# A change to a kernel

A Trainium2 kernel in raw Bass. Each change is traced through the code before it is run; then its result is given, and at the end why.

## The inputs

From the reference program:

~~~python
D_MODEL = 2048
BATCH = 1
SEQ = 256
DEPTH = 2
N_META = 16
HEAD_DIM = 64
SSM_WIDTH = D_MODEL // 2
SSM_GROUP = 16
SSM_GROUPS = SSM_WIDTH // SSM_GROUP
SSM_STATE = 64
FOX_WIDTH = D_MODEL // 4
FOX_HEADS = FOX_WIDTH // HEAD_DIM
DSA_WIDTH = D_MODEL - SSM_WIDTH - FOX_WIDTH
DSA_HEADS = DSA_WIDTH // HEAD_DIM
KV_RANK = D_MODEL // 16
IDX_HEADS = 16
IDX_DIM = 64
TOPK_MAX = 256
ROPE_THETA = 500000.0
ROT_DIM = HEAD_DIM // 4
D_FF = 11 * D_MODEL // 4
CONV_WIDTH = 3
Q_BLOCK = 128
LN_EPS = 1e-5
RMS_EPS = 1e-6
NEG_INF = -1e30
DT_MIN = 0.001
DT_MAX = 0.1
ALPHA = (2.0 * DEPTH) ** 0.25
BETA = (8.0 * DEPTH) ** -0.25
IN_SPLITS = (SSM_WIDTH, FOX_WIDTH, FOX_WIDTH, FOX_WIDTH, FOX_HEADS, DSA_WIDTH, KV_RANK,
             IDX_HEADS * IDX_DIM, IDX_DIM, IDX_HEADS)
IN_WIDTH = sum(IN_SPLITS)
SPLIT_POINTS = tuple(int(s) for s in np.cumsum(IN_SPLITS)[:-1])
GROUP_SPLIT_POINTS = (SSM_WIDTH, SSM_WIDTH + FOX_WIDTH)
kernel_name = 'hybrid_s5_fox_dsa_trunk'
~~~

The reference program's inputs, by name, type and shape:

~~~text
x: float32 [1, 256, 2048]
meta_tokens: float32 [16, 2048]
ln_in_g: float32 [2048]
ln_in_b: float32 [2048]
w_in: float32 [2, 2048, 4312]
ssm_lam_re: float32 [2, 64, 64]
ssm_lam_im: float32 [2, 64, 64]
ssm_log_dt: float32 [2, 64]
ssm_b_re: float32 [2, 64, 64, 16]
ssm_b_im: float32 [2, 64, 64, 16]
ssm_c_re: float32 [2, 64, 16, 64]
ssm_c_im: float32 [2, 64, 16, 64]
ssm_d: float32 [2, 1024]
ssm_glu_w: float32 [2, 1024, 1024]
ssm_glu_b: float32 [2, 1024]
fox_f_bias: float32 [2, 8]
kv_norm_g: float32 [2, 128]
w_kv_up: float32 [2, 128, 1024]
mix_norm_g: float32 [2, 2048]
w_out: float32 [2, 2048, 2048]
ln1_g: float32 [2, 2048]
ln1_b: float32 [2, 2048]
w_up: float32 [2, 2048, 11264]
conv_w: float32 [2, 3, 11264]
conv_b: float32 [2, 11264]
w_down: float32 [2, 5632, 2048]
ln2_g: float32 [2, 2048]
ln2_b: float32 [2, 2048]
~~~

## The kernel

This version passes the check below. Parts that the changes do not touch are left out, as marked.

~~~python
from contextlib import ExitStack
import concourse.bass as bass
import numpy as np
from concourse import mybir
F32 = mybir.dt.float32
F32R = mybir.dt.float32r
ALU = mybir.AluOpType
ACT = mybir.ActivationFunctionType
AX_X = mybir.AxisListType.X
P = 128
D_MODEL, SEQ, N_META, DEPTH = 2048, 256, 16, 2
NT = SEQ + N_META
HEAD = 64
# ... lines 14 to 18 left out
D_FF = 11 * D_MODEL // 4
ALPHA = (2.0 * DEPTH) ** 0.25
# ... lines 21 to 24 left out
SCALE = HEAD ** -0.5
TWO_PI_LOW = 6.283185
ROUND = 12582912.0
DT = D_MODEL // P
FT = D_FF // P
UT = SSM_W // P
ST = SSM_W // GROUP * STATE // P
MASK_T = 96
QT = [(s, min(MASK_T, NT - s)) for s in range(0, NT, MASK_T)]
NQ = len(QT)
KB = 4
SLOTS = 4
PHASES = {"in": (15, DT // KB, 1), "glu": (4, UT // KB, 4), "late": (2, DT // KB, 2), "gated": (8, UT // KB, 4),
# ... lines 38 to 42 left out
def first_block(layer, phase):
    names = list(PHASES)
    return layer * BLOCKS_PER_LAYER + sum(PHASES[n][0] * PHASES[n][1] for n in names[:names.index(phase)])
def first_group(layer, phase):
    names = list(PHASES)
    return layer * GROUPS_PER_LAYER + sum(PHASES[n][0] for n in names[:names.index(phase)])
# ... lines 49 to 54 left out
U0, CKV, FFIW, IQ0, FK0, FV0, FQ0, DQ0, IK, PADT = 0, 8, 9, 10, 18, 22, 26, 30, 34, 35
CH = 4
NJ = NT // CH
# ... lines 58 to 73 left out
CHUNKS = DT // 2
PIVOT = 3 * DT // 4
LAST_T0 = (N_META - 2, N_META)
UNITS = 2 * HEADS * NQ
S_BANKS = (4, 5, 3)
V_BANKS = (4, 5, 3, 0, 1, 7)
Y_BANKS = (2, 2, 2, 4, 5, 6)
# ... lines 81 to 92 left out
for _name, _cols in (("ln_in_g", DT), ("ln_in_b", DT), ("ln1_g", DEPTH * DT), ("ln1_b", DEPTH * DT),
                     ("ln2_g", DEPTH * DT), ("ln2_b", DEPTH * DT), ("mix_g", DEPTH * DT),
                     ("conv", DEPTH * FT * 8), ("glu_b", DEPTH * UT),
                     ("d_skip", DEPTH * UT), ("kv_g", DEPTH), ("f_bias", DEPTH),
                     ("lam_re", DEPTH * ST), ("lam_im", DEPTH * ST), ("log_dt", DEPTH * ST)):
# ... lines 98 to 102 left out
def hybrid_trunk(nc, x, stream, consts, params, ssm_b, ssm_c, w_kv, out):
    with ExitStack() as ctx:
# ... lines 105 to 108 left out
        def place(name, shape, dt=F32, at=None):
            size = 4 * int(np.prod(shape[1:]))
            where = cursor["at"] if at is None else at
            t = nc.alloc_sbuf_tensor_at(name, shape, dt, offset=where)
            if at is None:
                cursor["at"] += (size + 31) // 32 * 32
            return t, where + (size + 31) // 32 * 32
        h, _ = place("h", [P, DT, NT])
        x_lo, _ = place("x_lo", [P, DT, NT], F32R, at=base)
        raw, _ = place("raw", [P, SLOTS, KB, 2 * P])
        w_hi, _ = place("w_hi", [P, SLOTS, KB, 2 * P], F32R)
        par, _ = place("par", [P, PARAM_COLS])
        ones, _ = place("ones_p", [P, P])
        rstd, _ = place("rstd", [P, NT])
# ... lines 123 to 130 stand in the diff
        cpar, e = place("cpar", [P, 2, 8], at=e)
        w_lo, e = place("w_lo", [P, SLOTS, KB, 2 * P], F32R, at=e)
        w_lo_end = e
        hsum, _ = place("hsum", [P, 2, NT], at=ffn_end)
        assert e <= nc.sbuf_usable_end, (e, nc.sbuf_usable_end)
        end = nc.sbuf_usable_end
        sq_first, _ = place("sq_first", [P, DT, NT], at=high)
        sq_down, e = place("sq_down", [P, DT, NT], at=w_lo_end)
        assert e <= end, (e, end)
        proj, e = place("proj", [P, 36, NT], at=high)
        kv, e = place("kv", [P, 8, NT], at=e)
        y_lo = [place("gated_lo", [P, UT, NT], F32R, at=e)[0], place("attended_lo", [P, UT, NT], F32R, at=high)[0]]
        in_lo = [place("in_lo_a", [P, SLOTS // 2, KB, 2 * P], F32R, at=e)[0]]
        yssm, e = place("yssm", [P, UT, NT], at=e)
        gated_w = [place(f"gated_w{b}", [P, KB, 2 * P], F32R, at=a)[0] for b, a in enumerate(
            (high + 4 * NT * IQ0, high + 4 * NT * IQ0 + 4 * KB * 2 * P, high + 4 * NT * FV0, e))]
# ... lines 147 to 153 left out
        sq_out, _ = place("sq_out", [P, DT, NT], at=mixer_end)
# ... lines 155 to 166 left out
        y_at = (end - DT * NT * 4) // 32 * 32
        assert e <= y_at and w_lo_end <= y_at
        y_hi, e = place("y_hi", [P, DT, NT], F32R, at=y_at)
# ... lines 170 to 174 left out
        more_lo, e = place("in_lo_b", [P, SLOTS // 2, KB, 2 * P], F32R, at=e)
# ... lines 176 to 191 left out
        ps = ctx.enter_context(nc.psum_tensor("ps", [P, 8, 512], F32))
        def const(name, rows=P, cols=None):
            at, n = CONST[name]
            return cst[0:rows, at:at + (cols or n)]
        def rope_tile(r):
            if r < 9:
                return proj[:, IQ0 + r - 1 if r else IK, :]
# ... lines 199 to 205 left out
        def w_low(phase, slot):
            if phase == "in":
                return in_lo[slot // 2][:, slot % 2, :, :]
            return gated_w[slot][:, :, :] if phase in ("late", "gated", "fox", "out") else w_lo[:, slot, :, :]
        def rope_bank(r):
            return 2 if r >= 12 else 7
        def param(name, at, n=1, rows=P):
            o = PARAM[name][0] + at
            return par[0:rows, o:o + n]
        w_loaded = [sem(f"w_loaded{s}") for s in range(SLOTS)]
        block_used = sem("block_used")
        hi_made, in_lo_made, lo_made = sem("hi_made"), sem("in_lo_made"), sem("lo_made")
        psum_free = sem("psum_free")
# ... lines 219 to 224 left out
        h_made, xhi_made, xlo_made = sem("h_made"), sem("xhi_made"), sem("xlo_made")
        dt_made, freq_made, trig_made, c_made = (sem(n) for n in ("dt_made", "freq_made", "trig_made", "c_made"))
        turns_made, table_made, abs_made, zeroed = (sem(n) for n in ("turns_made", "table_made", "abs_made", "zeroed"))
# ... lines 228 to 243 left out
        yhi_made, ylo_made = sem("yhi_made"), sem("ylo_made")
# ... lines 245 to 250 left out
        def _(sp):
# ... lines 252 to 254 left out
            for b in range(SLOTS):
                sp.dma_start(raw[:, b, :, :], stream[b].rearrange("p (k m) -> p k m", k=KB)).then_inc(w_loaded[b], 16)
            for l in range(DEPTH):
                mixer, gates, ffn = (first_block(l, p) + SLOTS for p in ("in", "glu", "late"))
                end_at = min(first_block(l + 1, "in") + SLOTS, DEPTH * BLOCKS_PER_LAYER)
                for first, last, free, count in ((mixer, gates, in_lo_made, first_low(l, "in")),
                                                 (gates, ffn, block_used, gates - SLOTS),
                                                 (ffn, end_at, lo_made, first_low(l, "late"))):
                    with sp.Fori(0, (last - first) // SLOTS) as it:
                        for b in range(SLOTS):
                            src = stream[bass.ds(it * SLOTS + (first + b), 1), :, :].rearrange("a p (k m) -> p (a k) m", k=KB)
                            sp.wait_ge(free, it * SLOTS + (count + b + 1))
                            sp.dma_start(raw[:, b, :, :], src).then_inc(w_loaded[b], 16)
            for c in range(4):
                sp.wait_ge(h_made, CHUNKS * 2 * DEPTH + 2 * (c + 1))
# ... lines 270 to 272 left out
        def _(pool):
            nc.gpsimd.memset(ones[:, :], 1.0).then_inc(ones_made, 1)
            for l in range(DEPTH):
                if l:
                    pool.wait_ge(mean_made, 2 * l + 1)
                pool.dma_start(cst[:, :], consts).then_inc(mix_loaded, 16)
                pool.dma_start(wkv[:, :], w_kv[l]).then_inc(mix_loaded, 16)
                pool.dma_start(b_st[:, :, :, :, :], ssm_b[l]).then_inc(mix_loaded, 16)
                pool.dma_start(c_st[:, :, :, :, :], ssm_c[l]).then_inc(mix_loaded, 16)
                nc.gpsimd.memset(abp[:, :, :, :, :], 0.0).then_inc(zeroed, 1)
                nc.gpsimd.memset(cap[:, :, :, :, :, :], 0.0).then_inc(zeroed, 1)
# ... lines 284 to 290 stand in the diff
                with pe.Fori(0, groups // body) as it:
                    for g in range(body):
                        pe.wait_ge(psum_free, it * body + g0 + g + 1)
                        for b in range(blocks):
# ... lines 295 to 301 stand in the diff
                                mm = pe.matmul(ps[:, 4, 0:NT], ones[:, :], hsum[:, k, :], start=k == 0, stop=k == 1)
                            mm.then_inc(pivot_made, 1)
            def split_block(phase, slot, b, bank, tiles, rhs, ready=None, t0=0, part=range(KB)):
                lo_w = w_low(phase, slot)
                for kk in part:
                    k = b * KB + kk
                    if ready and k % 2 == 0:
                        pe.wait_ge(*ready(k))
                    hi, lo = (x[:, t0:NT] for x in rhs(k))
                    for j in range(2):
                        acc = ps[:, bank + j, t0:NT]
                        cols = slice(j * P, j * P + P)
                        pe.matmul(acc, lo_w[:, kk, cols], hi, start=k == 0, stop=False)
                        pe.matmul(acc, w_hi[:, slot, kk, cols], lo, start=False, stop=False)
# ... lines 316 to 321 stand in the diff
                for k in range(DT):
                    if k % 4 == 0:
                        pe.wait_ge(x_loaded[k // 4], 16)
                    mm = pe.matmul(ps[:, 4, 0:NT], ones[:, :], h[:, k, :], start=k == 0, stop=k == DT - 1)
                mm.then_inc(mean_made, 1)
                pe.wait_ge(sq_summed, 1)
                for k in range(2):
                    mm = pe.matmul(ps[:, 6, 0:NT], ones[:, :], sq_first[:, k, :], start=k == 0, stop=k == 1)
                mm.then_inc(var_made, 1)
            def layer_norm_sums(n):
                for g in range(PIVOT // 2, 8):
                    pe.wait_ge(centered, norm_base(n) + 4 + g - PIVOT // 2)
                    for k in range(2 * g, 2 * g + 2):
                        mm = pe.matmul(ps[:, 5, 0:NT], ones[:, :], h[:, k, :], start=k == PIVOT, stop=k == DT - 1)
                mm.then_inc(mean_made, 1)
                pe.wait_ge(sq_summed, n + 1)
                for k in range(4):
                    if k == 2:
                        pe.wait_ge(squared, norm_base(n) + 5)
                    tile = squares_of(n)[:, k if k < 2 else DT - 4 + k, :]
                    mm = pe.matmul(ps[:, 6, 0:NT], ones[:, :], tile, start=k == 0, stop=k == 3)
                mm.then_inc(var_made, 1)
            def decay_transposes(l, m):
# ... lines 345 to 347 left out
                for i in range(2 * CH):
                    mm = pe.transpose(ps[:, 4 + i // 4, i % 4 * P:i % 4 * P + P],
                                      abp[:, i // 2, i % 2, :, :].rearrange("p e q -> p (e q)"), const("ident"))
                mm.then_inc(abt_mm, 1)
            def chunk_kernel(l, m):
                pe.wait_ge(cap_made, l * UT + m + 1)
                pe.wait_ge(p_read, l * UT + m + 1)
                for c in range(2):
                    for e in range(4):
                        mm = pe.matmul(ps[32 * e:32 * e + 32, 6, 0:P], abp[:, CH - 1, c, e, :],
                                       cap[:, m % 2, c, e, 0:CH, :].rearrange("p k q -> p (k q)"), start=c == 0, stop=c == 1)
                mm.then_inc(k_mm, 1)
            def chunk_sums(l, m):
# ... lines 361 to 372 left out
                for c in range(2):
                    for s in range(CH):
                        for e in range(4):
                            rows = slice(32 * e, 32 * e + 32)
                            mm = pe.matmul(ps[:, 4 + e, c * NJ:c * NJ + NJ], abt[rows, s, c, :],
                                           proj[rows, U0 + m, s * NJ:s * NJ + NJ], start=s == 0, stop=s == CH - 1)
                mm.then_inc(p_made, 1)
            def chunk_outputs(l, m):
                pe.wait_ge(skip_made, l * UT + m + 1)
                pe.wait_ge(s_made, l * UT + m + 1)
                for k in range(CH):
                    pe.matmul(ps[:, 6, k * NJ:NT], kexp[:, k, :, :].rearrange("p e q -> p (e q)"),
                              proj[:, U0 + m, 0:(CH - k) * NJ], start=k == 0, stop=False)
                for r in range(CH):
                    for c in range(2):
                        for e in range(4):
                            mm = pe.matmul(ps[32 * e:32 * e + 32, 6, r * NJ + 1:r * NJ + NJ], cap[:, m % 2, c, e, r + 1, :],
                                           states[:, e, c, 0:NJ - 1], start=False, stop=r == CH - 1 and c == 1)
                mm.then_inc(y_mm, 1)
            def in_blocks(l, blocks):
                for n in blocks:
                    g, b = n // 4, n % 4
# ... lines 395 to 402 stand in the diff
                    r = ropes[half]
                    if r == 1:
                        pe.wait_ge(ckv_sd, l + 1)
                    elif r == 9:
                        pe.wait_ge(kv_made, 8 * (l + 1))
                    pe.wait_ge(p_read, l * UT + sums_before(step, half))
# ... lines 409 to 416 left out
                if half < len(kvs):
# ... lines 418 to 422 left out
                        pe.wait_ge(kv_made, l * 8 + t)
                    pe.matmul(ps[:, 7, 0:NT], wkv[:, t * P:(t + 1) * P], proj[:, PADT, :],
                              start=True, stop=True).then_inc(kv_mm, 1)
            def late_half(l, n):
                g, b = n // 8, n // 2 % 4
# ... lines 428 to 446 stand in the diff
                    pe.wait_ge(glu_sd, l + 1)
                pe.wait_ge(psum_free, first_group(l, "late") + (r - 13) // 2 + 1 + 2)
                pe.matmul(ps[:, rope_bank(r), 0:NT], const("perm"), rope_tile(r), start=True, stop=True).then_inc(rot_made, 1)
            def scores(l, n):
                kind, hd, q = n // (HEADS * NQ), n // NQ % HEADS, n % NQ
                qs, qn = QT[q]
                ke = qs + qn
                b = slice(64 * (hd % 2), 64 * (hd % 2) + 64)
# ... lines 455 to 457 left out
                if n == 2:
                    pe.wait_ge(psum_free, first_group(l, "late") + 2)
                if kind == 0:
                    pe.matmul(s, proj[b, FQ0 + hd // 2, qs:ke], proj[b, FK0 + hd // 2, 0:ke], start=True, stop=False)
                    pe.matmul(s, sel_r[:, HEADS + hd:HEADS + hd + 1].to_broadcast([P, qn]), cum[:, 0:ke],
                              start=False, stop=False)
                    mm = pe.matmul(s[:, qs:ke], ident_r[0:qn, 0:qn], causal_r[0:qn, 0:qn],
                                   start=False, stop=True)
                else:
                    pe.matmul(s, proj[b, DQ0 + hd // 2, qs:ke], kv[b, hd // 2, 0:ke], start=True, stop=False)
                    mm = pe.matmul(s, ident_r[0:qn, 0:qn], dsa_bias[0:qn, q, 0:ke], start=False, stop=True)
                mm.then_inc(score_made, 1)
            def prob_transposes(l, n):
# ... lines 471 to 475 left out
                for c in range(q + 1):
                    ks, kn = QT[c]
                    at = (q - c) * MASK_T
                    mm = pe.transpose(ps[0:kn, 6, at:at + qn], probs[0:qn, n % 3, ks:ks + kn], const("ident", qn, qn))
                mm.then_inc(ptr_made, 1)
            def weighted_values(l, n):
# ... lines 482 to 486 left out
                for c in range(q + 1):
                    ks, kn = QT[c]
                    mm = pe.matmul(ps[0:qn, 7, 0:HEAD], pt[0:kn, n % 2, q - c, 0:qn],
                                   v_tok[0:kn, kind, c, hd * HEAD:hd * HEAD + HEAD], start=c == 0, stop=c == q)
                mm.then_inc(o_made, 1)
            def transpose_values(l):
                for n in range(2 * NQ):
# ... lines 494 to 496 left out
                    for t in range(4):
                        src = proj[:, FV0 + t, ks:ks + kn] if n < NQ else kv[:, 4 + t, ks:ks + kn]
                        mm = pe.transpose(ps[0:kn, V_BANKS[n], t * P:t * P + P], src, const("ident"))
                    mm.then_inc(vt_made, 1)
            def index_scores(l, n):
                j, q = n // NQ, n % NQ
                qs, qn = QT[q]
                b = slice(64 * (j % 2), 64 * (j % 2) + 64)
                if n >= 4:
                    pe.wait_ge(idx_relu, l * 48 + n - 3)
                pe.matmul(ps[0:qn, 4 + n % 4, 0:qs + qn], proj[b, IQ0 + j // 2, qs:qs + qn],
                          proj[b, IK, 0:qs + qn], start=True, stop=True).then_inc(idx_mm, 1)
            def gate_half(l, i):
                g, n, part = i // 4, i // 2, i % 2
                if i % 4 == 0:
                    pe.wait_ge(psum_free, first_group(l, "glu") + g + 1)
                if part == 0:
                    pe.wait_ge(w_loaded[n % SLOTS], ((first_block(l, "glu") + n) // SLOTS + 1) * 16)
                for kk in range(2 * part, 2 * part + 2):
                    for j in range(2):
                        k = n % 2 * KB + kk
                        mm = pe.matmul(ps[:, 2 * (g % 2) + j, 0:NT], raw[:, n % SLOTS, kk, j * P:j * P + P],
                                       proj[:, U0 + k, :], start=k == 0, stop=k == UT - 1)
                if part:
                    mm.then_inc(block_used, 1)
            def output_transposes(l, kind, q):
# ... lines 523 to 527 left out
                for t in range(4):
                    mm = pe.transpose(ps[:, Y_BANKS[n], t * MASK_T:t * MASK_T + qn],
                                      y_tok[0:qn, kind, q, t * P:t * P + P], const("ident", qn, qn))
                mm.then_inc(yt_mm, 1)
            pe.wait_ge(ones_made, 1)
            first_norm_sums()
            for l in range(DEPTH):
                ln = 2 * l + 1
                in_blocks(l, range(4))
                pe.wait_ge(mix_loaded, 64 * (l + 1))
                for step in range(STEPS):
                    m = step // 2
                    pe.wait_ge(psum_free, first_group(l, "in") + groups_before(step - 1) + 2)
                    side_products(l, step, 0)
                    if step % 2 == 0:
                        in_blocks(l, blocks_at(step, 0) + blocks_at(step, 1))
                        if 1 <= m <= UT:
                            chunk_outputs(l, m - 1)
# ... lines 546 to 557 left out
                pe.wait_ge(psum_free, first_group(l, "in") + GROUPS_IN + 2)
                pe.wait_ge(y_read, UT * (l + 1))
                for q, (qs, qn) in enumerate(QT):
                    mm = pe.transpose(ps[0:qn, 6, 32 * q:32 * q + 24], proj[0:24, FFIW, qs:qs + qn], const("ident", 24, 24))
                mm.then_inc(iwt_made, 1)
# ... lines 563 to 575 left out
                for n in range(UNITS + 3):
# ... lines 577 to 583 left out
                    elif n < UNITS:
# ... lines 585 to 591 left out
                    if n == GATE_NORM:
                        pe.wait_ge(glu_summed, l + 1)
                        for j in range(2):
                            mm = pe.matmul(ps[:, 2, 0:NT], ones[:, :], gate_sq[:, 6 + j, :], start=j == 0, stop=j == 1)
                        mm.then_inc(glu_ms, 1)
                    if n in (FOX_NORM + 8, FOX_NORM + 10, FOX_NORM + 12):
                        output_transposes(l, 0, (n - FOX_NORM - 8) // 2)
                for n in range(4):
                    fox_block(l, n)
                for q in range(NQ):
# ... lines 602 to 613 stand in the diff
        def _(act):
            def cast(l, phase, n, loop=0):
                b = first_block(l, phase) + n
                slot = b % SLOTS
                act.wait_ge(w_loaded[slot], loop * (16 // SLOTS) + (b // SLOTS + 1) * 16)
                if b >= SLOTS:
                    act.wait_ge(block_used, loop + (b - SLOTS + 1))
                act.activation(w_hi[:, slot, :, :], raw[:, slot, :, :], ACT.Copy).then_inc(hi_made, 1)
            def layer_norm(n, gain, shift):
                if n == 0:
# ... lines 624 to 627 left out
                    act.activation(rstd[:, :], ps[:, 6, 0:NT], ACT.Sqrt, bias=LN_EPS, scale=1.0 / D_MODEL).then_inc(dev_made, 1)
# ... lines 629 to 632 left out
                for c in range(CHUNKS):
                    act.wait_ge(scaled, CHUNKS * n + c + 1)
                    for k in range(2 * c, 2 * c + 2):
                        last = act.activation(h[:, k, :], h[:, k, :], ACT.Identity, bias=param(shift[0], shift[1] + k),
                                              scale=param(gain[0], gain[1] + k))
                    last.then_inc(h_made, 1)
                    if n < 2 * DEPTH:
                        act.wait_ge(h_made, CHUNKS * n + c + 1)
                        act.activation(x_hi[:, 2 * c:2 * c + 2, :], h[:, 2 * c:2 * c + 2, :], ACT.Copy).then_inc(xhi_made, 1)
# ... lines 642 to 645 left out
            for n in range(SLOTS):
# ... lines 647 to 649 left out
            for l in range(DEPTH):
# ... lines 651 to 657 left out
                act.activation(flat[2], angle[:, :, :], ACT.Sin, scale=TWO_PI_LOW).then_inc(trig_made, 1)
                act.activation(flat[3], flat[1], ACT.Sin, bias=HALF_PI, scale=-TWO_PI_LOW).then_inc(trig_made, 1)
                def read_group(g):
                    act.wait_ge(block_used, first_block(l, "in") + 4 * (g + 1))
                    bank = 2 * (g % 2)
                    dst, src = proj[:, 2 * g:2 * g + 2, :], ps[:, bank:bank + 2, 0:NT]
                    if g < UT // 2:
                        dst = dst.rearrange("p m (r j) -> p m r j", r=CH)
                        src = src.rearrange("p m (j r) -> p m r j", r=CH)
# ... lines 667 to 672 stand in the diff
                    act.wait_ge(turns_made, n + 1)
                    if n:
                        act.wait_ge(s_made, n)
                    tr = turns[:, 0, :, :]
                    act.activation(turns[:, 1, :, :], tr, ACT.Abs).then_inc(abs_made, 1)
                    act.activation(table[:, 1, :, :], tr, ACT.Sin, scale=TWO_PI_LOW)
                    act.activation(table[:, 2, :, :], tr, ACT.Sin, scale=-TWO_PI_LOW)
                    act.activation(table[:, 3, :, :], tr, ACT.Sin, scale=TWO_PI_LOW)
                    act.wait_ge(abs_made, n + 1)
                    act.activation(table[:, 0, :, :], turns[:, 1, :, :], ACT.Sin, bias=HALF_PI, scale=-TWO_PI_LOW).then_inc(table_made, 1)
                def read_transposes(m):
                    act.wait_ge(abt_mm, l * UT + m + 1)
                    act.activation(abt[:, :, :, :].rearrange("p s c q -> p (s c q)").rearrange("p (b t) -> p b t", b=2), ps[:, 4:6, :],
                                   ACT.Copy).then_inc(abt_made, 1)
                def read_kernel(m):
                    act.wait_ge(k_mm, l * UT + m + 1)
                    for e in range(4):
                        rows = slice(32 * e, 32 * e + 32)
                        last = act.activation(kexp[rows, :, e, :], ps[rows, 6, 0:P].rearrange("p (k q) -> p k q", k=CH), ACT.Copy)
                    last.then_inc(kexp_made, 1)
                def read_outputs(m):
                    act.wait_ge(y_mm, l * UT + m + 1)
                    act.activation(proj[:, U0 + m, :].rearrange("p (j r) -> p r j", r=CH), ps[:, 6, 0:NT].rearrange("p (r j) -> p r j", r=CH),
                                   ACT.Copy).then_inc(y_read, 1)
# ... lines 697 to 700 left out
                for step in range(STEPS):
                    m = step // 2
                    if step == MS_STEP + 1:
                        act.wait_ge(ckv_ms, l + 1)
                        act.activation(rstd[:, :], ps[:, 7, 0:NT], ACT.Sqrt, bias=RMS_EPS, scale=1.0 / KV_RANK).then_inc(ckv_sd, 1)
# ... lines 706 to 711 left out
                    for i in range(4):
                        if i % 2 == 0 and kvs:
                            t = kvs[i // 2]
                            act.wait_ge(kv_mm, l * 8 + t + 1)
                            act.activation(kv[:, t, :], ps[:, 7, 0:NT], ACT.Copy).then_inc(kv_made, 1)
# ... lines 717 to 730 left out
                act.activation(proj[:, 0:UT, :], proj[:, 0:UT, :], ACT.Gelu_apprx_tanh).then_inc(gelu_made, 1)
                for n in range(6):
                    kn = QT[n % NQ][1]
                    act.wait_ge(vt_made, 6 * l + n + 1)
                    act.activation(v_tok[0:kn, n // NQ, n % NQ, :], ps[0:kn, V_BANKS[n], :], ACT.Copy).then_inc(v_made, 1)
                def gate_out(g):
                    if g < 4:
                        act.wait_ge(block_used, first_block(l, "glu") + 2 * (g + 1))
# ... lines 739 to 741 left out
                        sg.then_inc(psum_free, 1)
# ... lines 743 to 745 left out
                def half_cast(n):
                    if n % 2 == 0:
                        if n < GATED_FROM:
                            cast(l, "late", n // 2)
                        elif n < UNITS:
                            cast(l, "gated", (n - GATED_FROM) // 2)
                        else:
                            cast(l, "fox", (n - UNITS) // 2)
                for i in range(16):
                    for n in range(3 * i, 3 * i + 3):
# ... lines 756 to 759 left out
                        act.activation(relu[0:qn, n % 4, 0:qs + qn], ps[0:qn, 4 + n % 4, 0:qs + qn], ACT.Relu,
                                       scale=SCALE).then_inc(idx_relu, 1)
# ... lines 762 to 777 left out
                def output_deviations(kind):
                    act.wait_ge(ysq, 6 * l + NQ * (kind + 1))
                    for q in range(NQ):
                        n = NQ * kind + q
                        qn = QT[q][1]
                        act.activation(stat[0:qn, 4, n:n + 1], stat[0:qn, 3, n:n + 1], ACT.Sqrt, bias=RMS_EPS,
                                       scale=1.0 / 512).then_inc(ysd, 1)
                def high_part(c):
# ... lines 786 to 789 left out
                    src = yssm[:, 4 * c:4 * c + 4, :] if c < 2 else proj[:, 4 * c - 8:4 * c - 4, :]
                    act.activation(y_hi[:, 4 * c:4 * c + 4, :], src, ACT.Copy).then_inc(yhi_made, 1)
                for n in range(UNITS + 3):
                    if n < UNITS:
                        qs, qn = QT[n % NQ]
                        act.wait_ge(max_made, l * UNITS + n + 1)
                        if n >= 3:
                            act.wait_ge(ptr_made, l * UNITS + n - 2)
                        act.activation(probs[0:qn, n % 3, 0:qs + qn], ps[0:qn, S_BANKS[n % 3], 0:qs + qn], ACT.Exp,
                                       bias=stat[0:qn, 0, n % 4:n % 4 + 1],
                                       accum_out=stat[0:qn, 1, n % 4:n % 4 + 1]).then_inc(prob_made, 1)
# ... lines 801 to 807 stand in the diff
                        qn = QT[q][1]
                        act.wait_ge(ptr_made, l * UNITS + m + 1)
                        if m >= 2:
                            act.wait_ge(o_made, l * UNITS + m - 1)
                        act.activation(pt[0:MASK_T, m % 2, 0:q + 1, 0:qn],
                                       ps[0:MASK_T, 6, 0:NQ * MASK_T].rearrange("p (c t) -> p c t", c=NQ)[:, 0:q + 1, 0:qn],
                                       ACT.Copy).then_inc(pt_made, 1)
                    if n >= 3:
# ... lines 816 to 820 left out
                        act.activation(y_tok[0:qn, kind, q, hd * HEAD:(hd + 1) * HEAD], ps[0:qn, 7, 0:HEAD], ACT.Copy,
                                       scale=stat[0:qn, 2, m % 4:m % 4 + 1]).then_inc(o_read, 1)
                    if n == GATE_NORM + 2:
                        act.wait_ge(glu_ms, l + 1)
                        act.activation(rstd[:, :], ps[:, 2, 0:NT], ACT.Sqrt, bias=RMS_EPS, scale=1.0 / SSM_W).then_inc(glu_sd, 1)
# ... lines 826 to 847 left out
                layer_norm(ln, ("ln1_g", l * DT), ("ln1_b", l * DT))
                def convolve(g, odd, i=0):
                    n = FT * l + g
                    conv_at = PARAM["conv"][0] + n * 8
                    if isinstance(i, int):
                        src = par_t(conv_at + 8 * i)
                    else:
                        src = par[:, bass.ds(i * 8 + conv_at, 8)]
                    act.activation(cpar[:, odd, :], src, ACT.Copy).then_inc(cpar_made, 1)
                    act.wait_ge(cpar_made, i + n + 1)
                    act.wait_ge(block_used, i * 4 + (first_block(l, "up") + 4 * (g + 1)))
                    for j in range(2):
                        act.activation(conv[:, odd, j, :], ps[:, 2 * odd + j, 0:NT], ACT.Identity,
                                       bias=cpar[:, odd, j:j + 1], scale=cpar[:, odd, 2 + j:3 + j]).then_inc(conv_a, 1)
                    act.wait_ge(psum_free, i + (first_group(l, "up") + g + 3))
# ... lines 863 to 865 left out
                with act.Fori(0, FT - 2, 2) as i:
# ... lines 867 to 870 left out
                for n in range(4):
                    cast(l, "up", 4 * (FT - 1) + n)
                convolve(FT - 2, 0)
# ... lines 874 to 876 left out
                blocks = PHASES["down"][1]
# ... lines 878 to 886 left out
        def _(dve):
            steps = {"n": 0}
            def mark(ins):
                steps["n"] += 1
                ins.then_inc(dve_step, 1)
                return steps["n"]
            def after(n=None):
                dve.wait_ge(dve_step, steps["n"] if n is None else n)
            def spread(ap, n):
                return ap.unsqueeze(1).to_broadcast([ap.shape[0], n, ap.shape[1]])
            def low_part(l, phase, n, loop=0):
                b = first_block(l, phase) + n
                slot = b % SLOTS
                dve.wait_ge(hi_made, loop + (first_split(l, phase) + n + 1))
                dve.tensor_tensor(w_low(phase, slot), raw[:, slot, :, :], w_hi[:, slot, :, :].bitcast(F32),
                                  ALU.subtract).then_inc(in_lo_made if phase == "in" else lo_made, 1)
            def first_norm_stats():
                dve.wait_ge(mean_made, 1)
                for c in range(4):
                    h4 = h[:, 4 * c:4 * c + 4, :]
                    dve.scalar_tensor_tensor(out=h4, in0=spread(ps[:, 4, 0:NT], 4), scalar=-1.0 / D_MODEL, in1=h4,
                                             op0=ALU.mult, op1=ALU.add).then_inc(centered, 1)
                for c in range(1, 4):
# ... lines 910 to 912 left out
                    mark(dve.tensor_tensor(sq_first[:, 0:4, :], sq_first[:, 0:4, :], sq_first[:, 4 * c:4 * c + 4, :], ALU.add))
                after()
                dve.tensor_tensor(sq_first[:, 0:2, :], sq_first[:, 0:2, :], sq_first[:, 2:4, :], ALU.add).then_inc(sq_summed, 1)
            def take_pivot(n, c):
# ... lines 917 to 919 left out
                dve.scalar_tensor_tensor(out=h[:, t, :], in0=spread(ps[:, 4, 0:NT], t.stop - t.start), scalar=-1.0 / (P * PIVOT),
                                         in1=h[:, t, :], op0=ALU.mult, op1=ALU.add).then_inc(centered, 1)
            def fold_squares(n, c):
# ... lines 923 to 926 left out
                if c < 3:
                    mark(dve.tensor_tensor(sq[:, 0:4, :], sq[:, 0:4, :], sq[:, 4 * c:4 * c + 4, :], ALU.add))
                else:
                    mark(dve.tensor_tensor(sq[:, 0:2, :], sq[:, 0:2, :], sq[:, 2:4, :], ALU.add))
                    after()
                    dve.tensor_tensor(sq[:, 0:2, :], sq[:, 0:2, :], sq[:, PIVOT:PIVOT + 2, :], ALU.add).then_inc(sq_summed, 1)
            def layer_norm(n, low_parts=None):
                if n:
# ... lines 935 to 943 left out
                    def unshift(c):
                        h4 = h[:, 4 * c:4 * c + 4, :]
                        return mark(dve.tensor_tensor(h4, h4, spread(shift, 4), ALU.add))
# ... lines 947 to 958 left out
                for c in range(CHUNKS + 2):
                    if c < CHUNKS:
                        if n and c % 2 == 0:
                            after(unshifted[c // 2])
                        h2 = h[:, 2 * c:2 * c + 2, :]
                        dve.tensor_tensor(h2, h2, spread(rstd[:, :], 2), ALU.mult).then_inc(scaled, 1)
# ... lines 965 to 968 left out
                    if c >= 2 and n < 2 * DEPTH:
                        dve.wait_ge(xhi_made, CHUNKS * n + c - 1)
                        t = slice(2 * c - 4, 2 * c - 2)
                        dve.tensor_tensor(x_lo[:, t, :], h[:, t, :], x_hi[:, t, :].bitcast(F32),
                                          ALU.subtract).then_inc(xlo_made, 1)
            def residual(l, phase, g):
# ... lines 975 to 986 stand in the diff
                                                  op0=ALU.mult, op1=ALU.add))
                if g < PIVOT // 2 and phase not in ("gated", "fox"):
                    after()
                    n = PIVOT // 2 * (2 * l + (phase == "down")) + g
                    if g == 2:
                        dve.wait_ge(pivot_made, 2 * (2 * l + (phase == "down")) + 1)
                    if g == 0:
                        dve.tensor_copy(hsum[:, :, :], h2).then_inc(h_summed, 1)
                    else:
                        dve.wait_ge(h_summed, n)
                        dve.tensor_tensor(hsum[:, :, :], hsum[:, :, :], h2, ALU.add).then_inc(h_summed, 1)
            def turns_of(l, m):
# ... lines 999 to 1006 left out
                mark(dve.tensor_scalar(turns[:, 1, :, :], turns[:, 0, :, :], ROUND, ROUND, ALU.add, ALU.subtract))
# ... lines 1008 to 1022 left out
            def input_powers(l, m):
                n = l * UT + m
                dve.wait_ge(zeroed, 3 * (l + 1))
# ... lines 1026 to 1028 left out
                for half in range(2):
                    rows = slice(64 * half, 64 * half + 64)
# ... lines 1031 to 1042 left out
            def output_powers(l, m):
# ... lines 1044 to 1047 left out
                for half in range(2):
                    rows = slice(64 * half, 64 * half + 64)
                    last = dve.tensor_tensor(
                        cap[rows, m % 2, :, :, :, GROUP * half:GROUP * half + GROUP].rearrange("p c e k q -> p (c e) k q"),
                        terms[rows, 0, :, :, :], terms[rows, 1, :, :, :], ALU.add)
                last.then_inc(cap_made, 1)
            def kernel_skip(l, m):
                n = l * UT + m
                dve.wait_ge(kexp_made, n + 1)
                dve.scalar_tensor_tensor(out=kexp[:, 0, :, :], in0=const("ident").rearrange("p (e q) -> p e q", e=4),
                                         scalar=param("d_skip", n), in1=kexp[:, 0, :, :], op0=ALU.mult, op1=ALU.add).then_inc(skip_made, 1)
# ... lines 1059 to 1077 left out
            def make_states(l, m):
# ... lines 1079 to 1082 left out
                dve.tensor_tensor(states[:, :, :, :], t1, t2, ALU.add).then_inc(s_made, 1)
            dve.memset(rstd[:, :], 0.0).then_inc(psum_free, 2)
            dve.wait_ge(par_loaded, 16)
            layer_norm(0, (0, "in"))
            for l in range(DEPTH):
# ... lines 1088 to 1157 left out
                def rope(r):
# ... lines 1159 to 1162 left out
                    dve.tensor_tensor(rope_tile(r), rope_tile(r), side[:, 0, :], ALU.add).then_inc(roped, 1)
                def side_work(step, half):
# ... lines 1165 to 1169 left out
                    if step == MS_STEP and half == 0:
                        dve.wait_ge(psum_free, first_group(l, "in") + CKV // 2 + 1 + 2)
                        dve.tensor_tensor(side[:, 1, :], proj[:, CKV, :], proj[:, CKV, :], ALU.mult).then_inc(ckv_sq, 1)
# ... lines 1173 to 1236 left out
                def gate_apply(g):
                    dve.wait_ge(psum_free, first_group(l, "glu") + g + 3)
                    y2 = yssm[:, 2 * g:2 * g + 2, :]
                    dve.tensor_tensor(y2, y2, proj[:, U0 + 2 * g:U0 + 2 * g + 2, :], ALU.mult).then_inc(glu_made, 1)
# ... lines 1241 to 1248 left out
                for n in range(IDX_HEADS * NQ):
                    j, q = n // NQ, n % NQ
                    qs, qn = QT[q]
                    acc = work[0:qn, 0, q, 0:qs + qn]
                    src, wt = relu[0:qn, n % 4, 0:qs + qn], iw_tok[0:qn, q, 8 + j:9 + j]
                    dve.wait_ge(idx_relu, l * 48 + n + 1)
                    if j == 0:
                        dve.tensor_scalar(acc, src, wt, None, ALU.mult).then_inc(idx_used, 1)
                    else:
                        dve.wait_ge(idx_used, l * 48 + n - 2)
                        dve.scalar_tensor_tensor(out=acc, in0=src, scalar=wt, in1=acc, op0=ALU.mult,
                                                 op1=ALU.add).then_inc(idx_used, 1)
# ... lines 1261 to 1306 left out
                def low_y(c):
                    dve.wait_ge(yhi_made, 4 * l + c + 1)
                    src = yssm[:, 4 * c:4 * c + 4, :] if c < 2 else proj[:, 4 * c - 8:4 * c - 4, :]
                    dve.tensor_tensor(y_lo[c // 2][:, 4 * (c % 2):4 * (c % 2) + 4, :], src, y_hi[:, 4 * c:4 * c + 4, :].bitcast(F32),
                                      ALU.subtract).then_inc(ylo_made, 1)
                for n in range(UNITS + 2):
# ... lines 1313 to 1330 left out
                    if n == 1:
# ... lines 1332 to 1334 left out
                        dve.tensor_tensor(gate_sq[:, 6:8, :], gate_sq[:, 6:8, :], gate_sq[:, 4:6, :], ALU.add).then_inc(glu_summed, 1)
# ... lines 1336 to 1391 left out
                def convolve(g, odd, i=0):
# ... lines 1393 to 1405 left out
                    last.then_inc(psum_free, 1)
# ... lines 1407 to 1426 left out
                blocks = PHASES["down"][1]
# ... lines 1428 to 1446 left out
        at, n = CONST[name]
# ... lines 1448 to 1468 left out
    for part in (slice(0, HEADS), slice(32, 32 + HEADS)):
# ... lines 1470 to 1472 left out
def lay_out(i):
# ... lines 1474 to 1478 left out
        at = np.cumsum([0, 1024, 512, 512, 512, 8, 512, 128, 1024, 64, 16])
# ... lines 1480 to 1493 left out
    def tiles(a):
# ... lines 1495 to 1523 left out
~~~

## The check

Each version is built for the chip and then run in the instruction-level simulator with its race detector on. The run must end, and the outputs must be finite and agree with the reference within bounds. A version can fail by a data race, a semaphore race, a deadlock, NaN or inf, wrong values, a read of memory that it has not written, or a refusal by the build. The simulator fills memory that was never written with NaN and refuses most reads of bytes that still belong to an earlier tile.

## Change 1, to the kernel above

~~~diff
--- before.py
+++ after.py
@@ -123,8 +123,8 @@
         low = cursor["at"]
         x_hi, e = place("x_hi", [P, DT, NT], F32R, at=low)
         high = e
-        g_hi, e = place("g_hi", [P, FT, NT], F32R, at=high)
-        g_lo, ffn_end = place("g_lo", [P, FT, NT], F32R, at=e)
+        g_both, ffn_end = place("g_both", [P, 2, FT, NT], F32R, at=high)
+        g_hi, g_lo = g_both[:, 0, :, :], g_both[:, 1, :, :]
         conv, e = place("conv", [P, 2, 2, NT], at=ffn_end)
         gate, e = place("gate", [P, 2, NT], at=e)
         prod, e = place("prod", [P, 2, NT], at=e)
@@ -284,7 +284,9 @@
                 nc.gpsimd.memset(kexp[:, :, :, :], 0.0).then_inc(zeroed, 1)
         @block.tensor
         def _(pe):
-            def products(l, phase, rhs, ready, t0=0):
+            def query_t0(l):
+                return LAST_T0[0] if l == DEPTH - 1 else 0
+            def products(l, phase, rhs, ready, t0=0, wide=None):
                 groups, blocks, body = PHASES[phase]
                 b0, g0 = first_block(l, phase), first_group(l, phase)
                 s0 = first_low(l, phase)
@@ -295,7 +297,10 @@
                             n = g * blocks + b
                             slot = (b0 + n) % SLOTS
                             pe.wait_ge(lo_made, it * (body * blocks) + (s0 + n + 1))
-                            split_block(phase, slot, b, 2 * (g % 2), blocks * KB, rhs, ready if g == 0 else None, t0)
+                            if wide:
+                                wide_block(phase, slot, b, 2 * (g % 2), blocks * KB, wide, ready if g == 0 else None, t0)
+                            else:
+                                split_block(phase, slot, b, 2 * (g % 2), blocks * KB, rhs, ready if g == 0 else None, t0)
                         if phase != "up" and g == 2:
                             pe.wait_ge(h_summed, it * body + (PIVOT // 2 * (2 * l + (phase == "down")) + 2))
                             for k in range(2):
@@ -316,6 +321,19 @@
                         mm = pe.matmul(acc, w_hi[:, slot, kk, cols], hi, start=False, stop=k == tiles - 1)
                 if KB - 1 in part:
                     mm.then_inc(block_used, 1)
+            def wide_block(phase, slot, b, bank, tiles, both, ready, t0):
+                lo_w, n = w_low(phase, slot), NT - t0
+                for kk in range(KB):
+                    k = b * KB + kk
+                    if ready and k % 2 == 0:
+                        pe.wait_ge(*ready(k))
+                    hi_lo = both(k)[:, :, t0:NT]
+                    for j in range(2):
+                        cols = slice(j * P, j * P + P)
+                        pe.matmul(ps[:, bank + j, 0:2 * n].rearrange("p (h t) -> p h t", h=2), w_hi[:, slot, kk, cols], hi_lo,
+                                  start=k == 0, stop=False)
+                        mm = pe.matmul(ps[:, bank + j, 0:n], lo_w[:, kk, cols], hi_lo[:, 0, :], start=False, stop=k == tiles - 1)
+                mm.then_inc(block_used, 1)
             def x_parts(k):
                 return x_hi[:, k, :], x_lo[:, k, :]
             def first_norm_sums():
@@ -395,8 +413,9 @@
                     if b == 0:
                         pe.wait_ge(psum_free, first_group(l, "in") + g + 1)
                     pe.wait_ge(in_lo_made, first_low(l, "in") + n + 1)
+                    query = IQ0 <= 2 * g < IQ0 + 8 or FQ0 <= 2 * g < FQ0 + 4
                     split_block("in", (first_block(l, "in") + n) % SLOTS, b, 2 * (g % 2), DT, x_parts,
-                                (lambda k: (xlo_made, CHUNKS * 2 * l + k // 2 + 1)) if g == 0 else None)
+                                (lambda k: (xlo_made, CHUNKS * 2 * l + k // 2 + 1)) if g == 0 else None, query_t0(l) if query else 0)
             def side_products(l, step, half):
                 ropes, kvs = ROPE_STEPS.get(step, ()), KV_STEPS.get(step, ())
                 if half < len(ropes):
@@ -428,19 +447,21 @@
                 if n % 8 == 0:
                     pe.wait_ge(psum_free, first_group(l, "late") + 2 * g + 1)
                 pe.wait_ge(lo_made, first_low(l, "late") + n // 2 + 1)
-                split_block("late", (first_block(l, "late") + n // 2) % SLOTS, b, 0, DT, x_parts, part=range(2 * (n % 2), 2 * (n % 2) + 2))
+                split_block("late", (first_block(l, "late") + n // 2) % SLOTS, b, 0, DT, x_parts, None, query_t0(l),
+                            range(2 * (n % 2), 2 * (n % 2) + 2))
             def gated_half(l, n):
                 g, b = n // 4, n // 2 % 2
                 if n % 4 == 0:
                     pe.wait_ge(psum_free, first_group(l, "gated") + g + 2)
                 pe.wait_ge(lo_made, first_low(l, "gated") + n // 2 + 1)
                 split_block("gated", (first_block(l, "gated") + n // 2) % SLOTS, b, 0, UT, lambda k: (y_hi[:, k, :], y_lo[0][:, k, :]),
-                            (lambda k: (ylo_made, 4 * l + k // 4 + 1)) if n < 4 else None, part=range(2 * (n % 2), 2 * (n % 2) + 2))
+                            (lambda k: (ylo_made, 4 * l + k // 4 + 1)) if n < 4 else None, query_t0(l),
+                            range(2 * (n % 2), 2 * (n % 2) + 2))
             def fox_block(l, n):
                 pe.wait_ge(psum_free, first_group(l, "fox") + n + (1 if n else 2))
                 pe.wait_ge(lo_made, first_low(l, "fox") + n + 1)
                 split_block("fox", (first_block(l, "fox") + n) % SLOTS, 0, 2 * (n % 2), KB, lambda k: (y_hi[:, UT + k, :], y_lo[1][:, k, :]),
-                            (lambda k: (ylo_made, 4 * l + 3)) if n == 0 else None)
+                            (lambda k: (ylo_made, 4 * l + 3)) if n == 0 else None, query_t0(l))
             def late_rope(l, r):
                 pe.wait_ge(roped, l * ROPES + r)
                 if r == 13:
@@ -602,12 +623,12 @@
                     output_transposes(l, 1, q)
                 for n in range(4, 8):
                     fox_block(l, n)
-                products(l, "out", lambda k: (y_hi[:, UT + KB + k, :], y_lo[1][:, KB + k, :]), lambda k: (ylo_made, 4 * l + 4))
+                products(l, "out", lambda k: (y_hi[:, UT + KB + k, :], y_lo[1][:, KB + k, :]), lambda k: (ylo_made, 4 * l + 4), query_t0(l))
                 pe.wait_ge(psum_free, first_group(l, "out") + 8 + 2)
                 layer_norm_sums(ln)
                 products(l, "up", x_parts, lambda k: (xlo_made, CHUNKS * ln + k // 2 + 1), LAST_T0[0] if l == DEPTH - 1 else 0)
                 products(l, "down", lambda k: (g_hi[:, k, :], g_lo[:, k, :]), lambda k: (g_made, FT * l + k + 2),
-                         LAST_T0[1] if l == DEPTH - 1 else 0)
+                         LAST_T0[1] if l == DEPTH - 1 else 0, (lambda k: g_both[:, :, k, :]) if l == DEPTH - 1 else None)
                 pe.wait_ge(psum_free, first_group(l, "down") + 8 + 2)
                 layer_norm_sums(ln + 1)
         @block.scalar
@@ -667,6 +688,8 @@
                     if 2 * g == CKV:
                         for half in range(2):
                             act.activation(proj[64 * half:64 * half + 64, IK, :], ps[64:P, bank + 1, 0:NT], ACT.Copy)
+                    if l == DEPTH - 1 and (IQ0 <= 2 * g < IQ0 + 8 or FQ0 <= 2 * g < FQ0 + 4):
+                        dst, src = dst[:, :, LAST_T0[0]:NT], src[:, :, LAST_T0[0]:NT]
                     act.activation(dst, src, ACT.Copy, scale=SCALE if FQ0 <= 2 * g < FQ0 + 4 else 1.0).then_inc(psum_free, 1)
                 def wave_table(m):
                     n = l * UT + m
@@ -801,7 +824,8 @@
                     if n in (7, 15):
                         g = n // 8
                         act.wait_ge(block_used, first_block(l, "late") + 4 * (g + 1))
-                        act.activation(proj[:, DQ0 + 2 * g:DQ0 + 2 * g + 2, :], ps[:, 0:2, 0:NT], ACT.Copy, scale=SCALE).then_inc(psum_free, 1)
+                        t = slice(LAST_T0[0] if l == DEPTH - 1 else 0, NT)
+                        act.activation(proj[:, DQ0 + 2 * g:DQ0 + 2 * g + 2, t], ps[:, 0:2, t], ACT.Copy, scale=SCALE).then_inc(psum_free, 1)
                     if 2 <= n < UNITS // 2 + 2:
                         m = n - 2
                         q = m % NQ
@@ -975,12 +999,22 @@
                 blocks = PHASES[phase][1]
                 bank = 0 if phase == "gated" else 2 * (g % 2)
                 dve.wait_ge(block_used, first_block(l, phase) + blocks * (g + 1))
-                h2, acc = h[:, 2 * g:2 * g + 2, :], ps[:, bank:bank + 2, 0:NT]
+                h2, t = h[:, 2 * g:2 * g + 2, :], slice(LAST_T0[phase == "down"] if l == DEPTH - 1 else 0, NT)
+                acc = ps[:, bank:bank + 2, t]
                 if phase in ("fox", "out"):
-                    dve.tensor_tensor(h2, h2, acc, ALU.add).then_inc(psum_free, 1)
+                    dve.tensor_tensor(h2[:, :, t], h2[:, :, t], acc, ALU.add).then_inc(psum_free, 1)
                     dve.wait_ge(psum_free, first_group(l, phase) + g + 3)
+                elif phase == "down" and l == DEPTH - 1:
+                    n = NT - LAST_T0[1]
+                    mark(dve.scalar_tensor_tensor(out=h2[:, :, t], in0=x_lo[:, 2 * g:2 * g + 2, t].bitcast(F32), scalar=ALPHA,
+                                                  in1=ps[:, bank:bank + 2, 0:n], op0=ALU.mult, op1=ALU.add))
+                    after()
+                    dve.tensor_tensor(h2[:, :, t], h2[:, :, t], ps[:, bank:bank + 2, n:2 * n], ALU.add).then_inc(psum_free, 1)
+                    dve.wait_ge(psum_free, first_group(l, phase) + g + 3)
+                    mark(dve.scalar_tensor_tensor(out=h2, in0=x_hi[:, 2 * g:2 * g + 2, :].bitcast(F32), scalar=ALPHA, in1=h2,
+                                                  op0=ALU.mult, op1=ALU.add))
                 else:
-                    dve.scalar_tensor_tensor(out=h2, in0=x_lo[:, 2 * g:2 * g + 2, :].bitcast(F32), scalar=ALPHA,
+                    dve.scalar_tensor_tensor(out=h2[:, :, t], in0=x_lo[:, 2 * g:2 * g + 2, t].bitcast(F32), scalar=ALPHA,
                                              in1=acc, op0=ALU.mult, op1=ALU.add).then_inc(psum_free, 1)
                     dve.wait_ge(psum_free, first_group(l, phase) + g + 3)
                     mark(dve.scalar_tensor_tensor(out=h2, in0=x_hi[:, 2 * g:2 * g + 2, :].bitcast(F32), scalar=ALPHA, in1=h2,
~~~

### Trace

**1. Hunks in order.**
- Placement: `g_hi` and `g_lo` become views of one F32R tensor `g_both`.
- `products`: gains `wide`, with the helper `query_t0` before it; `wide_block` is added for "down" (banks 0–3).
- `in_blocks`, `late_half`, `gated_half`, `fox_block`, "out": start column 14 in layer 1. For "in" this covers only the IQ and FQ groups.
- "down" in layer 1: operand `g_both[:, :, k, :]`.
- ACT `read_group` and the DQ evacuation: columns 14:272 only in layer 1.
- DVE `residual`: PSUM reads narrowed, plus a two-read branch for the last "down".
- No semaphore is added.

**2. Placement.** FT = 44 and NT = 272, so one half is 44·272·4 = 47872 bytes = 1496·32. No padding existed between the old tensors, so `g_lo` keeps its address and `ffn_end` is unchanged. The intermediate `e` is overwritten by `conv, e = place("conv", ..., at=ffn_end)`. Every name still has an object; the views take the same three indices. The lines of `convolve` that write them are left out, and an AP slice is an ordinary operand.

**3. Arguments.** `split_block(phase, slot, b, bank, tiles, rhs, ready=None, t0=0, part=...)`. "late" passes `x_parts, None, query_t0(l), range(...)`; gated passes the lambda, ready, t0, part; fox passes ready, t0; "in" ends with ready, t0. All positions match. `products(l, "out", rhs, ready, t0)` matches as well.

**4. `wide_block` shapes.** t0 = 16, so n = 256 and 2n = 512. The output is one whole 2 KiB bank, [128, 2, 256]; the moving operand is `g_both[:, :, k, 16:272]`, also [128, 2, 256], with an outer step of 11968 elements, inside 16 bits. The Trainium skill's TensorE page gives 512 as the moving maximum for every dtype and its PSUM page gives 512 fp32 per bank. Both sides are F32R. It is legal, with nothing to spare.

**5. Accumulation.** At k = 0 the wide matmul has `start=True` over all 512 columns, which sets both halves' bits. The `lo_w` matmul then adds into 0:256. At k = 1..43 both use `start=False` and add. The result is w_hi·hi + w_lo·hi in 0:256 and w_hi·lo in 256:512: the same three products as `split_block`. Is a missing `stop` on 256:512 a fault? The PSUM page says `last_mm` has no observable effect; `chunk_outputs` likewise puts its only true `stop` on r = 3, c = 1, yet ACT reads 0:NT. On a chip it closes on the flag's definition, and in the check likely on that precedent.

**6. Counts in "down".** `mm.then_inc(block_used, 1)` fires once per block, on kk = 3, j = 1, the last matmul; the same page has matmuls complete in program order. `ready` is still waited on at even k with `g_made` at FT·l+k+2, covering tiles k and k+1. The old call read hi and lo behind that same wait.

**7. The DVE branch.** First read: `h2[:, :, t] = ALPHA*x_lo + ps[0:256]`, marked. Then `after()` waits for it. Second read: `h2 += ps[256:512]`, incrementing `psum_free`. Then `psum_free` is waited on before `h2 = ALPHA*x_hi + h2`. Could PE refill the bank between the reads? Only after `psum_free`, which follows the second read, and DVE finished the first at `after()`. Each instruction has one PSUM input. Shapes are [128, 2, 256] in both reads. Group g's increment count is still one.

Columns 0:16 of `h2` become ALPHA·x_hi + old h. Old h came from ACT's norm; DVE waited on `xhi_made` for it, and ACT incremented that after waiting `h_made`. Finite and ordered.

**8. Gated, fox, out in `residual`.** `LAST_T0[False]` = 14, `LAST_T0[True]` = 16. PE writes `ps[:, bank+j, 14:272]` and DVE reads the same columns. `h2` columns 0:14 keep old h plus ALPHA·x_hi, finite and nondegenerate, so later column-wise norms stay finite. The final rows need 16:272; the width-3 convolution reaches back to 14, which "out" supplies.

**9. Query tiles in "in".** IQ0 = 10 gives groups with 2g = 10, 12, 14, 16; FQ0 = 26 gives 26, 28. Neither catches 8 (ckv, FFIW), 18 (FK) or 22 (FV), so keys and values stay complete. PE and ACT use the same predicate. The rearranged case `g < UT // 2` is g < 4 and never coincides with it.

**10. What do columns 0:14 of those `proj` tiles hold in layer 1?** Rope, `index_scores` and `scores` still read columns from 0 for q = 0. `proj` and `g_both` both start at `high`; 36 tiles end inside g_hi's 44. In layer 0 "up" and "down" run from t0 = 0, so those bytes hold layer 0's finite g_hi. They were written in layer 0 before PE's "down" waits on `g_made`, so PE's later reads are ordered; DVE's rope reads follow PE's. The DQ tiles 30–33 sit in the same range. The bytes are not uninitialized; raw placement at fixed offsets attaches them to no released tile.

**11. Do the stale queries leak?** A query row affects only its own score row. `scores` row i uses query i; exp takes a per-row bias, `accum_out` is per row, `idx` accumulates per row in `work`. Tokens 0:14 of the attended result are finite and fox/out now skip them. The top-k lines are left out; the printed index scores stay on their own query's partition.

**12. Stale PSUM in "up".** The convolution still reads `ps[:, 2*odd+j, 0:NT]`, and "out" no longer refreshes columns 0:14. Bank 3 then holds what `scores` left: `S_BANKS[n % 3]` is 3 when n % 3 = 2, which is q = 2. The last is n = 47, a DSA unit with `dsa_bias`, so possibly about −1e30 in columns 0:14. Could that become inf? Bank 3 is one member of a pair; bank 2 holds transposed outputs or earlier moderate sums. A product of one 1e30-sized factor and a moderate one stays below 3e38. The product lines are left out. "down" reads g from column 16, whose taps reach 14 and 15, both fresh. No leak into an output; a small residual risk of inf on the way.

**13. DQ evacuation.** ACT copies `ps[:, 0:2, t]` to `proj[:, DQ0+2g:DQ0+2g+2, t]`, [128, 2, 258] both sides, matching the t0 of "late". The increment is unchanged, and `late_rope` still waits on it.

**14. Forecast.** No ordering fault, illegal operand or wrong arithmetic was found. The riskiest new access is the second "down" read, `ps[:, bank:bank + 2, n:2 * n]`; it is closed by `start=k == 0` over all 512 columns and by `psum_free` being incremented only on that read. The remaining doubt is stale columns 0:14 meeting a stricter check. A pass is expected.

Verdict before the run: it passes the check (chance of passing: 85 in 100).

### Result

The version read memory that it had not written, or went out of bounds.

~~~text
RuntimeError: Attempt to read data for sbuf tensor proj_66 (id: 23) accessed memory that's potentially conflicting with
  - g_both_57 (line 112, 
~~~

## Trying a fix

The message names a read of `proj_66` (id 23) from bytes that may conflict with `g_both_57`; 112 belongs to the `g_both` entry, which is cut there. Both tensors start at `high`. Layer 0's `g_both` is the last writer of those bytes, and layer 1 must rewrite every `proj` column it reads. Change 1 narrows the ACT copies into the IQ, FQ and DQ tiles to 14:272, yet `index_scores` and `scores` still read q = 0 from column 0, as does rope. Step 10 saw this and accepted it because the bytes were finite, but the check goes by which tensor wrote them. The repair here writes columns 0:14 as `proj`. Both narrowed copies are widened to 0:NT; the narrowed matmuls stay, since the copies can carry earlier PSUM columns.

~~~diff
--- before.py
+++ after.py
@@ -689,6 +689,4 @@
                         for half in range(2):
                             act.activation(proj[64 * half:64 * half + 64, IK, :], ps[64:P, bank + 1, 0:NT], ACT.Copy)
-                    if l == DEPTH - 1 and (IQ0 <= 2 * g < IQ0 + 8 or FQ0 <= 2 * g < FQ0 + 4):
-                        dst, src = dst[:, :, LAST_T0[0]:NT], src[:, :, LAST_T0[0]:NT]
                     act.activation(dst, src, ACT.Copy, scale=SCALE if FQ0 <= 2 * g < FQ0 + 4 else 1.0).then_inc(psum_free, 1)
                 def wave_table(m):
@@ -825,6 +823,5 @@
                         g = n // 8
                         act.wait_ge(block_used, first_block(l, "late") + 4 * (g + 1))
-                        t = slice(LAST_T0[0] if l == DEPTH - 1 else 0, NT)
-                        act.activation(proj[:, DQ0 + 2 * g:DQ0 + 2 * g + 2, t], ps[:, 0:2, t], ACT.Copy, scale=SCALE).then_inc(psum_free, 1)
+                        act.activation(proj[:, DQ0 + 2 * g:DQ0 + 2 * g + 2, :], ps[:, 0:2, 0:NT], ACT.Copy, scale=SCALE).then_inc(psum_free, 1)
                     if 2 <= n < UNITS // 2 + 2:
                         m = n - 2
~~~

Every query tile is again written whole under the name `proj`, with the same waits and increments as before. Columns 0:14 of the copied banks hold earlier finite products from full-width groups, as `convolve` already reads stale columns behind "up" in layer 1, and they reach only unused query rows. What remains is bank 3, where masked scores near -1e30 enter the convolution, and the 512-column accumulation in "down". Both look finite and legal, so a pass is likely. Chance of passing: 80 in 100.

The patched version read memory that it had not written, or went out of bounds.

~~~text
RuntimeError: Attempt to read data for sbuf tensor h_49 (id: 6) accessed memory that's potentially conflicting with
  - x_lo_50 (line 112, 
~~~

### A second try, on top of the first

The first fault is gone, and one that it hid now shows: `proj_66` is no longer named. The message names a read of `h_49` (id 6) and a conflict with `x_lo_50`, whose entry starts at line 112 and is cut. `x_lo` is placed at `base`, likely the address of `h`, so `h` is rebuilt over `x_lo` in `residual`. Change 1 narrowed that first write to 14:272 for "gated" and 16:272 for the last "down", but the following `x_hi` instruction reads all of `h2`. Columns 0:14 and 0:16 are still `x_lo` there; trace step 8 called them old `h`. Every column must be written as `h` before the `x_hi` instruction reads it. "gated" gets its full width back. "down" holds two 256-column halves in PSUM, so its first 16 columns get ALPHA times `x_lo` separately.

~~~diff
--- before.py
+++ after.py
@@ -1004,4 +1004,5 @@
                 elif phase == "down" and l == DEPTH - 1:
                     n = NT - LAST_T0[1]
+                    mark(dve.tensor_scalar(h2[:, :, 0:LAST_T0[1]], x_lo[:, 2 * g:2 * g + 2, 0:LAST_T0[1]].bitcast(F32), ALPHA, None, ALU.mult))
                     mark(dve.scalar_tensor_tensor(out=h2[:, :, t], in0=x_lo[:, 2 * g:2 * g + 2, t].bitcast(F32), scalar=ALPHA,
                                                   in1=ps[:, bank:bank + 2, 0:n], op0=ALU.mult, op1=ALU.add))
@@ -1012,6 +1013,6 @@
                                                   op0=ALU.mult, op1=ALU.add))
                 else:
-                    dve.scalar_tensor_tensor(out=h2[:, :, t], in0=x_lo[:, 2 * g:2 * g + 2, t].bitcast(F32), scalar=ALPHA,
-                                             in1=acc, op0=ALU.mult, op1=ALU.add).then_inc(psum_free, 1)
+                    dve.scalar_tensor_tensor(out=h2, in0=x_lo[:, 2 * g:2 * g + 2, :].bitcast(F32), scalar=ALPHA,
+                                             in1=ps[:, bank:bank + 2, 0:NT], op0=ALU.mult, op1=ALU.add).then_inc(psum_free, 1)
                     dve.wait_ge(psum_free, first_group(l, phase) + g + 3)
                     mark(dve.scalar_tensor_tensor(out=h2, in0=x_hi[:, 2 * g:2 * g + 2, :].bitcast(F32), scalar=ALPHA, in1=h2,
~~~

Both first writes now cover all 272 columns of `h2` before the `x_hi` instruction reads them; "fox" and "out" update an `h` that is already whole. The added mark precedes `after()`, which waits for both marked writes, and `psum_free` still rises once per group. "gated" adds stale, finite columns of banks 0 and 1 to unused tokens. The first real run of `wide_block` and the masked scores left in bank 3 remain as risks, so a pass is likely but not certain. Chance of passing: 77 in 100.

The patched version passed the check.

The run confirms that whole first writes of `h` clear the second message, and that the wide accumulation in "down" passes; the patched version was not run on a chip. The patch ends both refusals by writing the bytes under the name that is read. It does not make the skipped values right: columns 0:14 of the query tiles and of the "gated" sums in layer 1 now take what earlier groups left in PSUM, and columns 0:16 in "down" get no product. In the printed lines they reach only unused rows, so for the outputs the patch only quiets the check. It gives up the narrowed query copies and the narrowed "gated" update. That bank 3 holds masked scores near -1e30 rests on the left-out lines that fill `dsa_bias`, and no run isolated it.

## Why change 1 failed

The deciding rule in both faults is the check's: most reads of bytes that still belong to another tensor are refused, whatever finite value they hold. In the first, ACT's 272-column copies had protected the readers by rewriting each query tile as `proj` in every layer. The write in `rope` comes too late, since it takes the same columns as an input.

The second fault falls under the same rule. `x_lo` shares bytes with `h`, so after each norm but the last those bytes belong to `x_lo`. Before the change, the first `scalar_tensor_tensor` of "gated" and of "down" took all of `x_lo` and wrote all of `h2`, which gave the bytes back to `h` before anything read them. "fox" and "out" only add to an `h` already rebuilt, so their narrowed updates can stay.

On a chip (not run) the stale query values are finite and reach only query rows 0–13 in the printed lines; the top-k lines are left out. The unrebuilt columns held `x_lo` without the factor `ALPHA` or a product, wrong but finite. They belong to tokens that the final rows, 16:272, do not use in layer 1.

The trace in hindsight. Step 10 reached the exact bytes, then closed them wrongly: "raw placement at fixed offsets attaches them to no released tile." That was assumed, although the stated check "refuses most reads of bytes that still belong to an earlier tile". Being finite and ordered was the wrong test: it speaks about a chip, while the checker asks under which name the bytes were last written. Comparing the narrowed `dst` with the full-width `rope_tile(r)` would have shown the refusal.

Steps 7 and 8 made the second slip by taking the skipped columns for old `h`. The placement `place("x_lo", [P, DT, NT], F32R, at=base)` should have raised the question of what shares those bytes, and `in0=x_lo` with `out=h2` shows `h` being rebuilt from it.

Step 11's row-by-row argument supports harmlessness to the output, not passing. Step 12's doubt about stale PSUM in columns 0:14 was not the failure: the patched version passed with the wide read in `convolve` unchanged. Steps 4 and 5, on the shapes and the accumulation of `wide_block`, held.

To carry over. When a change narrows the columns written to an SBUF tensor that shares bytes with another, list every read that still spans the old width and check that each column was written under that same tensor's name since the other used the bytes. Do this for every narrowed write, including one that rebuilds a tensor in place over its own source. For most reads, finite, ordered leftovers of another tensor do not satisfy this check.
